# One transformer block: convolution, grouped attention, norms and gated feed-forward

A Trainium2 kernel in raw Bass, and a series of changes to it. Each change is traced through the code, then its result is given.

The kernel projects x through w_in tile by tile, runs convolution and attention for four KV heads, merges them, projects through w_out, normalises, and then runs a gated feed-forward and a second norm. Each w_in tile lands by DMA in one of two raw slots, ACT rounds it into w_hi, Pool writes the remainder into w_lo, and PE sums three products per 128-row block of it into a PSUM bank. A prologue transposes x into act_hi and act_lo and projects K and V into res (V by way of yc); the head loop then runs 24 units per KV head, with the score, transpose and value steps placed by STEPS. The engines are ordered only by counted semaphores: w_in_s, w_hi_s and w_lo_s for weights, unit_s and the copy counts for PSUM banks, and further counts for softmax, norms and output.

## The inputs

The reference program's inputs, by name, type and shape:

~~~text
x: float32 [1, 1024, 1024]
w_in: float32 [1, 1024, 6656]
conv_w: float32 [1, 3, 1024]
attn_sinks: float32 [1, 16]
w_out: float32 [1, 1024, 1024]
ln1_g: float32 [1, 1024]
ln1_b: float32 [1, 1024]
w_gate: float32 [1, 1024, 2816]
w_up: float32 [1, 1024, 2816]
w_down: float32 [1, 2816, 1024]
ln2_g: float32 [1, 1024]
ln2_b: float32 [1, 1024]
~~~

## The kernel

This version passes the check below. Parts that the changes do not touch are left out, as marked.

~~~python
from contextlib import ExitStack
import numpy as np
import concourse.bass as bass
from concourse import mybir
F32 = mybir.dt.float32
F32R = mybir.dt.float32r
ALU = mybir.AluOpType
ACT = mybir.ActivationFunctionType
AX_X = mybir.AxisListType.X
P = 128
D = 1024
S = 1024
DT = D // P
HALF = 512
HD = 64
NQ, NKV = 16, 4
G = NQ // NKV
NB = S // P
DFF = 2816
FT = DFF // P
NG = FT // 2
ALPHA = 2.0 ** 0.25
EPS = 1e-5
NEG = -1e30
SCALE = HD ** -0.5
COL_Q, COL_K, COL_V = 0, D, D + NKV * HD
COL_CB = COL_V + NKV * HD
COL_CC, COL_CH, COL_GC, COL_GA = (COL_CB + D * n for n in (1, 2, 3, 4))
PRO_TILES = 4
TILES = [("q", 0), ("q", 1), ("ga", 0), ("ga", 1)] + [(x, j) for j in (0, 1) for x in ("cc", "ch", "gc", "cb")]
PRO_UNITS = [(0, 0), (1, 0), (0, 1), (1, 1), (2, 0), (2, 1), (3, 0), (3, 1)]
NT = len(TILES)
IN_TILES = PRO_TILES + NKV * NT
OUT_TILES = 2 * DT
COLS = {"q": COL_Q, "ga": COL_GA, "cc": COL_CC, "ch": COL_CH, "cb": COL_CB, "gc": COL_GC}
def head_schedule():
    first = 4
    steps = []
    for u in range(2 * NT):
        v = u - first
        if v >= 2 and v % 2 == 0 and (v - 2) // 2 < NB:
            steps.append(("scores", (v - 2) // 2))
        steps.append(("unit", u))
        if v >= 3 and v % 2 == 1 and (v - 3) // 2 < NB:
            steps.append(("turn", (v - 3) // 2))
        if v >= 4 and v % 2 == 0 and (v - 4) // 2 < NB:
            steps.append(("values", (v - 4) // 2))
    return steps
STEPS = head_schedule()
WARM = [26, 4, 4, 4, 0]
LAST = [("unit", 0), ("rows", 0), ("unit", 1), ("silu", 0), ("rows", 1), ("unit", 2), ("rows", 2), ("unit", 3),
        ("silu", 1)] + [("rows", i) for i in range(3, NB)]
SOFT = 8
def turned(n, kb):
    return 0 if n == 0 else 2 * n - 1 + kb
NTURN = 2 * NB - 1
def build(nc, x, w_in, conv_w, sinks, w_out, ln1_g, ln1_b, w_gate, w_up, w_down, ln2_g, ln2_b, out):
    ctx = ExitStack()
    with ctx:
        def sem(name):
            return ctx.enter_context(nc.semaphore(name))
        def sb(stack, name, shape, dt=F32):
            return stack.enter_context(nc.sbuf_tensor(name, shape, dt))
# ... lines 64 to 135 left out
        ps = ctx.enter_context(nc.psum_tensor("ps", [P, 8, HALF], F32))
        SCORE, TURN, OUT = 3, 5, 7
# ... lines 138 to 170 left out
        def half(h):
            return slice(h * HALF, (h + 1) * HALF)
        def blk(n):
            return slice(n * P, (n + 1) * P)
        def fp(ap):
            return ap.bitcast(F32)
        def unit_bank(u):
            return u % 3
        def consumed(k, u):
            kind, j = TILES[u // 2]
            h = u % 2
            if kind == "q":
                return q_lo_s, 8 * k + 4 * j + 2 * h + 2
            if kind == "ga":
                return ga_s, 4 * k + 2 * j + h + 1
            if kind == "cc":
                return cc_s, 4 * k + 2 * j + h + 1
            if kind == "gc":
                return gc_s, 4 * k + 2 * j + h + 1
            return conv_s, 24 * k + 12 * j + (4 * h + 1 if kind == "ch" else 11 + h)
        def ffn_raw(s):
            return raw_b[:, s] if s < 2 else raw[:, s - 2] if s < 4 else raw_d[:, s - 4]
        def ffn_hi(s):
            return w_hi_b[:, s] if s < 2 else w_hi[:, s - 2] if s < 4 else wd_hi[:, s - 4]
        def ffn_lo(s):
            return w_lo_b[:, s] if s < 2 else w_lo[:, s - 2] if s < 4 else wd_lo[:, s - 4]
        def out_slot(v):
            return 4 + v % 2 if v in (10, 11, 14, 15) else 2 + v % 2
        def out_slot_free(v):
            return v - 1 if v < 10 else DT if v < 12 else v - 3
        def out_hi(v):
            hi = ffn_hi(out_slot(v))
            return hi if v not in (10, 11, 14, 15) else hi.rearrange("p (t c) -> p t c", c=P)
        def out_lo(v):
            lo = ffn_lo(out_slot(v))
            return lo if v not in (10, 11, 14, 15) else lo.rearrange("p (t c) -> p t c", c=P)
        OB = 4
        MEAN, VAR, INV = 6, 7, 5
        ROW_BANKS = [4, 6, 4, 6, 0, 2, 4, 6]
        def row_out(i):
            return raw_b[:, i % 4].rearrange("p t c -> p (t c)") if i % 4 < 2 else raw_d[:, i % 4 - 2]
        def row_banks(i):
            return ps[:, ROW_BANKS[i]:ROW_BANKS[i] + 2, :]
        @block.sync
        def _(sp):
            def load_w(tile_slot, w, col):
                src = w[0, :, bass.ds(col, P)].rearrange("(t p) c -> p t c", p=P)
                sp.dma_start(raw[:, tile_slot], src).then_inc(w_in_s[tile_slot], 16)
            for i in range(NB):
                sp.dma_start(xs[:, i, :], x[0, blk(i), :]).then_inc(x_in[i], 16)
                if i in (0, 3):
                    load_w(i // 3, w_in, COL_K + P * (i // 3))
            with nc.allow_non_contiguous_dma(reason="per-channel parameters, loaded once"):
                sp.dma_start(snk[:], sinks[0:1, :].partition_broadcast(P)).then_inc(params_in, 16)
                for t in range(3):
                    sp.dma_start(cw[:, :, t], conv_w[0, t].rearrange("(m p) -> p m", p=P)).then_inc(params_in, 16)
                for dst, src in ((lng, ln1_g), (lnb, ln1_b)):
                    sp.dma_start(dst[:], src[0].rearrange("(m p) -> p m", p=P)).then_inc(params_in, 16)
            for t in (2, 3):
                sp.wait_ge(w_lo_s, t - 1)
                load_w(t % 2, w_in, COL_V + P * (t - 2))
            with sp.Fori(0, NKV) as k:
                for i, (kind, j) in enumerate(TILES):
                    sp.wait_ge(w_lo_s, k * NT + (PRO_TILES + i - 1))
                    load_w(i % 2, w_in, k * (2 * P) + (COLS[kind] + P * j))
            def load_ffn(g, s):
                if s < 4:
                    w = (w_gate, w_up)[s % 2]
                    src = w[0, :, bass.ds(g * (2 * P) + P * (s // 2), P)].rearrange("(t p) c -> p t c", p=P)
                else:
                    src = w_down[0, bass.ds(g * (2 * P) + P * (s - 4), P), :]
                sp.dma_start(ffn_raw(s), src).then_inc(fw_in[s], 16)
            for v in range(OUT_TILES):
                sp.wait_ge(w_lo_s, IN_TILES + v - 1)
                load_w(v % 2, w_out, P * (v % DT))
                if v == DT:
                    sp.wait_ge(merge_s, 2 * NKV)
                    load_ffn(0, 0)
                    load_ffn(0, 1)
            for s in (2, 3):
                sp.wait_ge(w_lo_s, IN_TILES + OUT_TILES - 3 + s)
                load_ffn(0, s)
            sp.wait_ge(out_s, OUT_TILES)
            load_ffn(0, 4)
            load_ffn(0, 5)
            with sp.Fori(1, NG) as g:
                for s in range(6):
                    sp.wait_ge(fw_lo_s, g * 6 + (s - 5))
                    load_ffn(g, s)
            sp.wait_ge(scaled_s, 2 * DT)
            for n, row in enumerate((ln2_g, ln2_b)):
                sp.dma_start(ln2_rows[:, n, :], row[0:1, :].partition_broadcast(P)).then_inc(rows_in, 16)
            for i in range(NB - 1):
                sp.wait_ge(rout_s, i + 1)
                sp.dma_start(out[0, blk(i), :], row_out(i)).then_inc(stored[i % 4], 16)
            i = NB - 1
            for b, half_done in enumerate((rout_s, last_s)):
                sp.wait_ge(half_done, NB if b == 0 else 1)
                sp.dma_start(out[0, blk(i), half(b)], row_out(i)[:, half(b)]).then_inc(stored[i % 4], 16)
            for i in range(4):
                sp.wait_ge(stored[i], 16 * (NB // 4 + (i == 3)))
        @block.gpsimd
        def _(pool):
            pool.memset(ident[:], 0.0).then_inc(tables, 1)
            pool.wait_ge(tables, 1)
            pool.affine_select(out=ident[:], in_=ident[:], compare_op=ALU.not_equal, fill=1.0, base=0,
# ... lines 277 to 291 left out
            def low_part(count, slot):
                pool.wait_ge(w_hi_s, count)
                pool.tensor_tensor(w_lo[:, slot], raw[:, slot], fp(w_hi[:, slot]), ALU.subtract).then_inc(w_lo_s, 1)
            for t in range(6):
                low_part(t + 1, t % 2)
            def merge(k, h):
                pool.wait_ge(conv_s, k * 24 + (23 + h))
                pool.wait_ge(o_s, k * (3 * NB) + (3 * NB // 2) * (h + 1))
                both = res[:, bass.ds(k * 2, 2), half(h)]
                pool.tensor_tensor(both, both, tga[:, :, half(h)], ALU.add).then_inc(merge_s, 1)
            with pool.Fori(0, NKV) as k:
# ... lines 303 to 306 left out
                merge(k, 1)
            def ffn_low_part(g, s):
                pool.wait_ge(fw_hi_s, g * 6 + (s + 1))
                pool.tensor_tensor(ffn_lo(s), ffn_raw(s), fp(ffn_hi(s)), ALU.subtract).then_inc(fw_lo_s, 1)
            def channel_sum(q, m):
                if m == 0:
                    return
                pool.wait_ge(res_s, OB + DT * q + m + 1)
                first = res[:, 0, half(q)] if m == 1 else acc[:]
                if m == 1:
                    if q:
                        pool.wait_ge(stat_s, 1)
                else:
                    pool.wait_ge(acc_s, 7 * q + m - 1)
                pool.tensor_tensor(acc[:], first, res[:, m, half(q)], ALU.add).then_inc(acc_s, 1)
            def even_squares(q):
                for m in (2, 4, 6):
                    pool.wait_ge(sq_s, 8 * q + m + 1)
                    if m > 2:
                        pool.wait_ge(even_s, 3 * q + m // 2 - 1)
                    pool.tensor_tensor(sq_acc[:, 0], sq_acc[:, 0], sq[:, 0], ALU.add).then_inc(even_s, 1)
            def out_low_part(v):
                pool.wait_ge(w_hi_s, IN_TILES + v + 1)
                pool.tensor_tensor(out_lo(v), raw[:, v % 2], fp(out_hi(v)), ALU.subtract).then_inc(w_lo_s, 1)
            for v in range(DT):
                out_low_part(v + 2)
                channel_sum(0, v)
            for v in (10, 11):
                out_low_part(v)
            even_squares(0)
            for v in (12, 13):
                out_low_part(v)
            ffn_low_part(0, 0)
            for v in range(3):
                channel_sum(1, v)
            out_low_part(14)
            channel_sum(1, 3)
            ffn_low_part(0, 1)
            out_low_part(15)
            channel_sum(1, 4)
            channel_sum(1, 5)
            ffn_low_part(0, 2)
            channel_sum(1, 6)
            ffn_low_part(0, 3)
            channel_sum(1, 7)
            even_squares(1)
            ffn_low_part(0, 4)
            ffn_low_part(0, 5)
            with pool.Fori(1, NG) as g:
                for s in range(6):
                    ffn_low_part(g, s)
            pool.wait_ge(rows_in, 32)
            for i in range(NB):
# ... lines 360 to 364 left out
        def _(act):
            def high_part(landed, slot, free, count):
                act.wait_ge(w_in_s[slot], landed)
                if free is not None:
                    act.wait_ge(free, count)
                act.activation(w_hi[:, slot], raw[:, slot], ACT.Copy).then_inc(w_hi_s, 1)
            def x_high(i):
                act.wait_ge(x_turned, i + 1)
                st, cg = i // 2, i % 2
                act.activation(act_hi[:, 4 * cg:4 * cg + 4, blk(st)],
                               ps[:, 4 + i % 4, :].rearrange("p (c s) -> p c s", c=4), ACT.Copy).then_inc(x_hi_s, 1)
            for i in range(16):
                x_high(i)
                if i == 1:
                    high_part(16, 0, None, 0)
                if i == 7:
                    high_part(16, 1, None, 0)
            for n, (t, h) in enumerate(PRO_UNITS):
                act.wait_ge(unit_s, n + 1)
                bank = ps[:, unit_bank(n + 1), :]
                if t < 2:
                    act.wait_ge(x_lo_s, 16)
                    for e in range(2):
                        for to in range(2):
                            act.activation(res[to * HD:(to + 1) * HD, 2 * (2 * t + e), half(h)],
                                           bank[e * HD:(e + 1) * HD, :], ACT.Copy).then_inc(k_copied, 1)
                else:
                    i = n - 4
                    if i >= 2:
                        act.wait_ge(v_turned, i - 1)
                    act.activation(yc[:, half(i % 2)], bank, ACT.Copy).then_inc(v_copied, 1)
                if h == 1:
                    high_part(16 * ((t + 2) // 2 + 1), t % 2, unit_s, n + 1)
            act.wait_ge(v_kept, 8)
            with act.Fori(0, NKV) as k:
                act.activation(ks_hi[:], res[:, bass.ds(k * 2, 1), :].rearrange("p a s -> p (a s)"), ACT.Copy).then_inc(prep_act, 1)
                act.activation(vs[:, :, 0:HD],
                               res[:, bass.ds(k * 2 + 1, 1), 0:NB * HD].rearrange("p a (b d) -> p (a b) d", b=NB),
                               ACT.Copy).then_inc(prep_act, 1)
                for step, n in STEPS:
                    if step == "unit":
                        kind, j = TILES[n // 2]
                        h = n % 2
                        bank = ps[:, unit_bank(n), :]
                        done = k * (2 * NT) + (2 * PRO_TILES + n + 1)
                        if kind in ("q", "ga", "cc", "gc"):
                            act.wait_ge(unit_s, done)
                        if kind == "q":
                            for e in range(2):
                                rows = slice(e * HD, (e + 1) * HD)
                                act.activation(q_st[rows, 2 * j + e, half(h)], bank[rows, :],
                                               ACT.Copy).then_inc(q_hi_s, 1)
                        elif kind == "ga":
                            act.activation(tga[:, j, half(h)], bank, ACT.Tanh, scale=0.5).then_inc(ga_s, 1)
                        elif kind == "cc":
                            if j:
                                act.wait_ge(conv_s, k * 24 + 12)
                            act.activation(ccs[:, half(h)], bank, ACT.Copy).then_inc(cc_s, 1)
                        elif kind == "gc":
                            if j:
                                act.wait_ge(conv_s, k * 24 + 10)
                            act.activation(tgc[:, half(h)], bank, ACT.Tanh, scale=0.5).then_inc(gc_s, 1)
                        if h == 1:
                            i = n // 2
                            high_part(k * (16 * NT // 2) + 16 * ((PRO_TILES + i + 2) // 2 + 1), i % 2, unit_s, done)
                    elif step == "scores":
                        lo = P if n == 0 else 0
                        act.wait_ge(soft_s, k * (SOFT * NB) + (SOFT * n + 5))
                        act.activation(sink_e[:], sink_d[:], ACT.Exp).then_inc(exp_s, 1)
# ... lines 434 to 436 left out
                    elif step == "turn":
                        for kb in range(1 if n == 0 else 0, 2):
                            i = k * NTURN + (turned(n, kb) + 1)
                            act.wait_ge(turn_s, i)
                            act.activation(pt_hi[:, kb], ps[:, TURN + kb, :], ACT.Copy).then_inc(pt_hi_s, 1)
                    else:
                        act.wait_ge(values_s, k * NB + (n + 1))
                        if n:
                            act.wait_ge(o_s, k * (3 * NB) + 3 * n)
                        act.activation(o_lo[:], ps[HD:P, OUT, :], ACT.Copy).then_inc(olo_s, 1)
                act.wait_ge(merge_s, k * 2 + 1)
            for h in range(2):
                act.wait_ge(merge_s, 2 * (NKV - 1) + h + 1)
                for m in range(DT):
                    act.activation(m_hi[h][:, m], res[:, m, half(h)], ACT.Copy, scale=0.5).then_inc(m_hi_s, 1)
            def ffn_high_part(g, s, free, count):
                act.wait_ge(fw_in[s], (g + 1) * 16)
                act.wait_ge(free, count)
                act.activation(ffn_hi(s), ffn_raw(s), ACT.Copy).then_inc(fw_hi_s, 1)
            def squares(q, ms=range(DT)):
                for m in ms:
                    act.wait_ge(cen_s, 8 * q + m + 1)
                    if m >= 2 and 3 * q + (m - 2) // 2:
                        act.wait_ge((even_s, odd_s)[m % 2], 3 * q + (m - 2) // 2)
                    dst = sq_acc[:, m] if m < 2 else sq[:, m % 2]
                    act.activation(dst, res[:, m, half(q)], ACT.Square).then_inc(sq_s, 1)
            def root(q):
                act.wait_ge(stat_s, 3 * q + 2)
                act.activation(std[:], ps[:, VAR, 0:4], ACT.Sqrt, bias=eps[:]).then_inc(std_s, 1)
            def norm_high(q, ms):
                for m in ms:
                    act.wait_ge(norm_s, 8 * q + m + 1)
                    act.activation(act_hi[:, m, half(q)], res[:, m, half(q)], ACT.Identity,
                                   bias=lnb[:, m:m + 1]).then_inc(n_hi_s, 1)
            def out_high_part(v):
                act.wait_ge(w_in_s[v % 2], 16 * ((IN_TILES + v) // 2 + 1))
                act.wait_ge(out_s, out_slot_free(v))
                act.activation(out_hi(v), raw[:, v % 2], ACT.Copy).then_inc(w_hi_s, 1)
            act.wait_ge(params_in, 16 * 6)
            for v in range(2, 12):
                out_high_part(v)
            squares(0, range(4))
            out_high_part(12)
            squares(0, range(4, DT))
            out_high_part(13)
            root(0)
            ffn_high_part(0, 0, out_s, DT)
            out_high_part(14)
            norm_high(0, range(4))
            ffn_high_part(0, 1, out_s, DT)
            out_high_part(15)
            norm_high(0, range(4, DT))
            ffn_high_part(0, 2, out_s, 13)
            ffn_high_part(0, 3, out_s, 14)
            def silu(g, h, t):
                act.wait_ge(f_s, g * 8 + (4 * h + 2 * t + 1))
                if h:
                    act.wait_ge(hid_s, g * 12 + (3 * t + 1))
                act.activation(tanh_g[:, t], ps[:, 2 * t, :], ACT.Tanh, scale=0.5).then_inc(silu_s, 1)
                act.wait_ge(hid_s, g * 12 + (6 * h + 3 * t + 2))
                act.activation(hid_hi[:, t, half(h)], hid[:, t], ACT.Copy, scale=0.5).then_inc(silu_s, 1)
            squares(1)
            silu(0, 0, 0)
# ... lines 500 to 514 left out
            def row_centre(i):
                act.wait_ge(bn_s, 4 * i + 3)
                act.activation(std2[:, i % 2:i % 2 + 1], mv[:, i % 2, 1:2], ACT.Sqrt, bias=eps[:]).then_inc(std2_s, 1)
                act.wait_ge(bn_s, 4 * i + 4)
                if i >= 4:
                    act.wait_ge(stored[i % 4], 16 * (i // 4))
                for bs in ((0, 2),) if i < NB - 1 else ((0, 1), (1, 2)):
                    cols = slice(bs[0] * HALF, bs[1] * HALF)
                    act.activation(row_out(i)[:, cols].rearrange("p (b s) -> p b s", s=HALF),
                                   row_banks(i)[:, bs[0]:bs[1]], ACT.Identity,
                                   bias=neg_mean[:, i % 2:i % 2 + 1]).then_inc(rcen_s, 1)
# ... lines 526 to 531 left out
        def _(dve):
            dve.wait_ge(tables, 13)
            for i in range(16):
                dve.wait_ge(x_hi_s, i + 1)
                st, cg = i // 2, i % 2
                dst = (slice(None), slice(4 * cg, 4 * cg + 4), blk(st))
                dve.tensor_tensor(act_lo[dst], ps[:, 4 + i % 4, :].rearrange("p (c s) -> p c s", c=4),
                                  fp(act_hi[dst]), ALU.subtract).then_inc(x_lo_s, 1)
            for i in range(4):
                j, h = i // 2, i % 2
                dve.wait_ge(v_turned, i + 1)
                src = ps[:, 3 + i % 2, :].rearrange("p (b e d) -> p e b d", b=4, e=2)
                for e in range(2):
                    dst = res[:, 2 * (2 * j + e) + 1, 4 * HD * h:4 * HD * (h + 1)].rearrange("p (b d) -> p b d", b=4)
                    dve.tensor_copy(dst, src[:, e]).then_inc(v_kept, 1)
            dve.wait_ge(params_in, 16 * 6)
            with dve.Fori(0, NKV) as k:
                def prep_done(n):
                    dve.wait_ge(prep_dve, k * 9 + n)
                dve.wait_ge(prep_act, k * 2 + 1)
                dve.tensor_tensor(ks_lo[:], res[:, bass.ds(k * 2, 1), :].rearrange("p a s -> p (a s)"),
                                  fp(ks_hi[:]), ALU.subtract).then_inc(prep_dve, 1)
                dve.wait_ge(prep_act, k * 2 + 2)
                dve.tensor_tensor(vs[:, :, HD:2 * HD],
                                  res[:, bass.ds(k * 2 + 1, 1), 0:NB * HD].rearrange("p a (b d) -> p (a b) d", b=NB),
                                  fp(vs[:, :, 0:HD]), ALU.subtract).then_inc(prep_dve, 1)
                for g in range(G):
                    dve.scalar_tensor_tensor(out=bias[:, g], in0=negdist[:], scalar=slope[:, g:g + 1], in1=mask[:],
                                             op0=ALU.mult, op1=ALU.add).then_inc(prep_dve, 1)
                prep_done(6)
                dve.tensor_scalar(slope[:], slope[:], 2.0 ** (-8.0 * G / NQ), None, ALU.mult).then_inc(prep_dve, 1)
                dve.tensor_copy(snkc[:], snk[:, bass.ds(k * G, G)]).then_inc(prep_dve, 1)
                dve.tensor_copy(cwc[:], cw[:, bass.ds(k * 2, 2), :]).then_inc(prep_dve, 1)
                prep_done(9)
                def conv_done(j, n):
                    if 12 * j + n:
                        dve.wait_ge(conv_s, k * 24 + (12 * j + n))
                def unit(n):
# ... lines 570 to 580 left out
                    elif kind == "ch":
                        dve.wait_ge(unit_s, done)
                        dve.wait_ge(cc_s, k * 4 + (2 * j + h + 1))
                        conv_done(j, 4 * h)
# ... lines 585 to 599 left out
                    elif kind == "cb":
                        dve.wait_ge(unit_s, done)
                        conv_done(j, 10 + h)
                        dve.tensor_tensor(res[:, bass.ds(k * 2 + j, 1), cols].rearrange("p a s -> p (a s)"), bank,
                                          yc[:, cols], ALU.mult).then_inc(conv_s, 1)
                def soft_done(n, step):
                    if SOFT * n + step:
                        dve.wait_ge(soft_s, k * (SOFT * NB) + (SOFT * n + step))
                def softmax(n):
# ... lines 609 to 617 left out
                    soft_done(n, 3)
                    dve.tensor_scalar(neg_m[:], mx[:], -1.0, None, ALU.mult).then_inc(soft_s, 1)
                    dve.tensor_tensor(sink_d[:], snkc[:], mx[:], ALU.subtract).then_inc(soft_s, 1)
                def normalise(n):
                    lo = P if n == 0 else 0
                    dve.wait_ge(exp_s, k * (5 * NB) + (5 * n + 5))
                    dve.tensor_tensor(rden[:], rsum[:], sink_e[:], ALU.add).then_inc(soft_s, 1)
                    soft_done(n, 6)
                    dve.reciprocal(rden[:], rden[:]).then_inc(soft_s, 1)
                    soft_done(n, 7)
                    dve.tensor_tensor(prob[:, :, lo:], prob[:, :, lo:],
                                      rden[:].rearrange("p (g o) -> p g o", o=1).broadcast_to([P, G, 2 * P - lo]),
                                      ALU.mult).then_inc(soft_s, 1)
                def gate_attention(n):
                    def o_done(i):
                        if 3 * n + i:
                            dve.wait_ge(o_s, k * (3 * NB) + (3 * n + i))
# ... lines 635 to 638 left out
                    for e in range(2):
                        dve.tensor_tensor(o_sum[e * HD:(e + 1) * HD], o_ps[:, e], lo[:, e], ALU.add).then_inc(o_s, 1)
                    o_done(2)
                    dve.wait_ge(ga_s, k * 4 + 4)
# ... lines 643 to 660 left out
            def mixer_low(h, m):
                dve.wait_ge(m_hi_s, DT * h + m + 1)
                dve.scalar_tensor_tensor(out=m_lo[h][:, m], in0=res[:, m, half(h)], scalar=0.5,
                                         in1=fp(m_hi[h][:, m]), op0=ALU.mult, op1=ALU.subtract).then_inc(m_lo_s, 1)
            def x_sum(h, m):
                dve.wait_ge(m_lo_s, DT * h + m + 1)
                dve.tensor_tensor(res[:, m, half(h)], fp(act_hi[:, m, half(h)]), fp(act_lo[:, m, half(h)]),
                                  ALU.add).then_inc(xsum_s, 1)
            def centre(q):
                def odd_squares(m):
                    dve.wait_ge(sq_s, 8 * q + m + 1)
                    if m > 3:
                        dve.wait_ge(odd_s, 3 * q + m // 2 - 1)
                    dve.tensor_tensor(sq_acc[:, 1], sq_acc[:, 1], sq[:, 1], ALU.add).then_inc(odd_s, 1)
# ... lines 675 to 682 left out
            def invert(q):
                dve.wait_ge(std_s, q + 1)
                dve.reciprocal(inv[:], std[:]).then_inc(inv_s, 1)
            def norm_low(q, m):
                dve.wait_ge(n_hi_s, 8 * q + m + 1)
                dve.scalar_tensor_tensor(out=act_lo[:, m, half(q)], in0=res[:, m, half(q)], scalar=lnb[:, m:m + 1],
                                         in1=fp(act_hi[:, m, half(q)]), op0=ALU.add,
                                         op1=ALU.subtract).then_inc(n_lo_s, 1)
            def normalise_half(q, ms):
                dve.wait_ge(stat_s, 3 * q + 3)
                dve.wait_ge(sq_s, 8 * q + 8)
                for m in ms:
                    tile = res[:, m, half(q)]
                    dve.scalar_tensor_tensor(out=tile, in0=tile, scalar=lng[:, m:m + 1], in1=ps[:, INV, :],
                                             op0=ALU.mult, op1=ALU.mult).then_inc(norm_s, 1)
                    if m > ms[0]:
                        norm_low(q, m - 1)
                norm_low(q, ms[-1])
            def scale_residual(q):
                dve.wait_ge(n_lo_s, 8 * q + 8)
                for m in range(DT):
                    dve.tensor_scalar(res[:, m, half(q)], res[:, m, half(q)], lnb[:, m:m + 1], ALPHA,
                                      ALU.add, ALU.mult).then_inc(scaled_s, 1)
            dve.memset(acc[:], 0.0).then_inc(res_s, OB)
            for m in range(DT):
                mixer_low(0, m)
            for v in range(OUT_TILES):
                h, m = v // DT, v % DT
                if h == 0:
                    x_sum(0, m)
                dve.wait_ge(out_s, v + 1)
                dve.wait_ge(xsum_s, DT * 2 if h else 2 * m + 1)
                dve.scalar_tensor_tensor(out=res[:, m, half(h)], in0=res[:, m, half(h)], scalar=ALPHA,
                                         in1=ps[:, v % OB, :], op0=ALU.mult, op1=ALU.add).then_inc(res_s, 1)
                if h == 0:
                    mixer_low(1, m)
                    x_sum(1, m)
                if v == DT + 1:
                    dve.wait_ge(res_s, OB + DT)
                    centre(0)
                if v == DT + 3:
# ... lines 724 to 728 left out
            def hidden(g, h, t):
# ... lines 730 to 738 left out
                dve.scalar_tensor_tensor(out=hid_lo[:, t, half(h)], in0=hid[:, t], scalar=0.5,
                                         in1=fp(hid_hi[:, t, half(h)]), op0=ALU.mult,
                                         op1=ALU.subtract).then_inc(hid_s, 1)
            dve.wait_ge(res_s, OB + OUT_TILES)
            centre(1)
            hidden(0, 0, 0)
# ... lines 745 to 749 left out
            def add_down(g, v):
                h, m = v // DT, v % DT
                dve.wait_ge(d_s, g * 16 + (v + 1))
                dve.tensor_tensor(res[:, m, half(h)], res[:, m, half(h)], ps[:, 4 + v % 4, :],
                                  ALU.add).then_inc(add_s, 1)
# ... lines 755 to 763 left out
            def row_stats(i):
                k = i % 2
                for b in range(2):
                    dve.wait_ge(ot_s, 2 * i + b + 1)
                    dve.bn_stats(bn[:, k, b], row_banks(i)[:, b]).then_inc(bn_s, 1)
                dve.wait_ge(bn_s, 4 * i + 2)
                dve.bn_aggr(mv[:, k], bn[:, k].rearrange("p b s -> p (b s)")).then_inc(bn_s, 1)
                dve.wait_ge(bn_s, 4 * i + 3)
                dve.tensor_scalar(neg_mean[:, k:k + 1], mv[:, k, 0:1], -1.0, None, ALU.mult).then_inc(bn_s, 1)
            def row_scale(i):
                k = i % 2
                dve.wait_ge(std2_s, i + 1)
                dve.reciprocal(inv2[:, k:k + 1], std2[:, k:k + 1]).then_inc(inv2_s, 1)
                dve.wait_ge(inv2_s, i + 1)
                for b in range(1 if i < NB - 1 else 2):
                    cols = slice(0, D) if i < NB - 1 else half(b)
                    dve.wait_ge(rcen_s, i + b + 1)
                    dve.scalar_tensor_tensor(out=row_out(i)[:, cols], in0=row_out(i)[:, cols],
                                             scalar=inv2[:, k:k + 1], in1=ln2_rows[:, 0, cols], op0=ALU.mult,
                                             op1=ALU.mult).then_inc(rgam_s, 1)
# ... lines 784 to 794 left out
        def _(pe):
            def product(bank, w_h, w_l, a_hi, a_lo, tiles, ready=None):
                for t in range(tiles):
                    if ready is not None:
                        ready(t)
                    pe.matmul(bank, w_h(t), a_hi(t), start=(t == 0), stop=False)
                    pe.matmul(bank, w_h(t), a_lo(t), start=False, stop=False)
                    last = pe.matmul(bank, w_l(t), a_hi(t), start=False, stop=(t == tiles - 1))
                return last
            def project(slot, h, bank, ready=None):
                return product(ps[:, bank, :], lambda t: w_hi[:, slot, t], lambda t: w_lo[:, slot, t],
                               lambda t: act_hi[:, t, half(h)], lambda t: act_lo[:, t, half(h)], DT, ready)
            pe.wait_ge(tables, 2)
            def warm_up(n):
                for _ in range(n):
                    pe.transpose(ps[:, 3, 0:P], ident[:], ident[:])
            def turn_x(i):
                st, cg = i // 2, i % 2
                pe.wait_ge(x_in[st], 16)
                if i >= 4:
                    pe.wait_ge(x_lo_s, i - 3)
                for c in range(4):
                    last = pe.transpose(ps[:, 4 + i % 4, blk(c)], xs[:, st, blk(4 * cg + c)], ident[:])
                last.then_inc(x_turned, 1)
            def turn_v(i):
                pe.wait_ge(v_copied, i + 1)
                if i >= 2:
                    pe.wait_ge(v_kept, 2 * (i - 1))
                for b in range(4):
                    last = pe.transpose(ps[:, 3 + i % 2, blk(b)], yc[:, (i % 2) * HALF + b * P:(i % 2) * HALF + (b + 1) * P],
                                        ident[:])
                last.then_inc(v_turned, 1)
            def weave(at, ready=None):
                def hook(t):
                    if ready is not None:
                        ready(t)
                    if t in at:
                        at[t]()
                return hook
            warm_up(WARM[0])
            for i in range(8):
                turn_x(i)
                if i % 2:
                    warm_up(WARM[1 + i // 2])
            turns = [{4: lambda: turn_x(8), 5: lambda: turn_x(9), 7: lambda: turn_x(10)},
                     {0: lambda: turn_x(11), 2: lambda: turn_x(12), 3: lambda: turn_x(13),
                      5: lambda: turn_x(14), 6: lambda: turn_x(15)}]
            for n, (t, h) in enumerate(PRO_UNITS):
                pe.wait_ge(w_lo_s, t + 1)
                if n >= 3:
                    if n - 3 < 4:
                        pe.wait_ge(k_copied, 4 * (n - 2))
                    else:
                        pe.wait_ge(v_copied, n - 6)
                hook = weave(turns[n] if n < 2 else {},
                             (lambda c: pe.wait_ge(x_lo_s, 7 + c // 4)) if n == 0 else None)
                if n > 0:
                    pe.wait_ge(x_lo_s, 16 if h else 8)
                project(t % 2, h, unit_bank(n + 1), hook).then_inc(unit_s, 1)
                if n >= 5:
                    turn_v(n - 5)
            turn_v(3)
            pe.wait_ge(v_kept, 8)
            with pe.Fori(0, NKV) as k:
                for step, n in STEPS:
                    if step == "unit":
                        if n % 2 == 0:
                            pe.wait_ge(w_lo_s, k * NT + (PRO_TILES + n // 2 + 1))
                        if n == 2:
                            pe.wait_ge(prep_dve, k * 9 + 1)
                        if n >= 3:
                            pe.wait_ge(*consumed(k, n - 3))
                        project((n // 2) % 2, n % 2, unit_bank(n)).then_inc(unit_s, 1)
                    elif step == "scores":
                        if n == 0:
# ... lines 870 to 900 left out
                pe.wait_ge(o_s, k * (3 * NB) + (3 * NB - 1))
            def mean(q):
                pe.wait_ge(acc_s, 7 * (q + 1))
                pe.matmul(ps[:, MEAN, :], mean_of[:], acc[:], start=True, stop=True).then_inc(stat_s, 1)
            def variance(q):
                pe.wait_ge(even_s, 3 * (q + 1))
                pe.wait_ge(odd_s, 3 * (q + 1))
                for b in range(4):
                    for part in range(2):
                        last = pe.matmul(ps[:, VAR, b:b + 1], sq_acc[:, part, blk(b)], mean_of[:, 0:1],
                                         start=(part == 0), stop=(part == 1))
                last.then_inc(stat_s, 1)
            def spread(q):
                pe.wait_ge(inv_s, q + 1)
                for b in range(4):
                    last = pe.matmul(ps[:, INV, blk(b)], inv[:, b:b + 1].broadcast_to([P, P]), ident[:],
                                     start=True, stop=True)
                last.then_inc(stat_s, 1)
            def project_out(h, v, w, bank, at={}):
                pe.wait_ge(w_lo_s, v + (IN_TILES + 1))
                pe.wait_ge(res_s, v + 1)
                return product(ps[:, bank, :], lambda t: out_hi(w)[:, t], lambda t: out_lo(w)[:, t],
                               lambda t: m_hi[h][:, t], lambda t: m_lo[h][:, t], DT,
                               weave(at, lambda t: pe.wait_ge(m_lo_s, DT * h + t + 1))).then_inc(out_s, 1)
            with pe.Fori(0, DT // OB) as i:
                for e in range(OB):
                    project_out(0, i * OB + e, e, e)
            for v in range(DT, 2 * DT):
                project_out(1, v, v, v % OB, {DT + 1: {0: lambda: mean(0)}, DT + 3: {4: lambda: variance(0)},
                                              DT + 4: {2: lambda: spread(0)}}.get(v, {}))
            def gate_up(g, h, s, ready=None):
                if h == 0:
                    pe.wait_ge(fw_lo_s, g * 6 + (s + 1))
                w_h, w_l = ffn_hi(s), ffn_lo(s)
                product(ps[:, s, :], lambda t: w_h[:, t], lambda t: w_l[:, t],
                        lambda t: act_hi[:, t, half(h)], lambda t: act_lo[:, t, half(h)], DT,
                        ready).then_inc(f_s, 1)
            def down(g, h, m):
                v = h * DT + m
                if m == 0:
                    pe.wait_ge(fw_lo_s, g * 6 + 6)
                    pe.wait_ge(hid_s, g * 12 + 6 * (h + 1))
                if v >= 4:
                    pe.wait_ge(add_s, g * 16 + (v - 3))
                product(ps[:, 4 + v % 4, :], lambda t: wd_hi[:, t, blk(m)], lambda t: wd_lo[:, t, blk(m)],
                        lambda t: hid_hi[:, t, half(h)], lambda t: hid_lo[:, t, half(h)], 2).then_inc(d_s, 1)
            head_hooks = {0: {4: lambda: mean(1)}, 2: {1: lambda: variance(1), 5: lambda: spread(1)}}
            for s in range(4):
                pe.wait_ge(res_s, OUT_TILES + s + 1)
                gate_up(0, 0, s, weave(head_hooks.get(s, {}),
                                       (lambda t: pe.wait_ge(n_lo_s, t + 1)) if s == 0 else None))
            def second_half(g, s):
                pe.wait_ge(hid_s, g * 12 + (3 * (s // 2) + 1 + s % 2))
                gate_up(g, 1, s, (lambda t: pe.wait_ge(n_lo_s, DT + t + 1)) if s == 0 else None)
            with pe.Fori(0, NG - 1) as g:
                for s in range(4):
# ... lines 957 to 986 left out
_INS = ["x", "w_in", "conv_w", "attn_sinks", "w_out", "ln1_g", "ln1_b", "w_gate", "w_up", "w_down", "ln2_g", "ln2_b"]
def kernel(**inputs):
# ... lines 989 to 992 left out
    for name in _INS:
        a = np.ascontiguousarray(inputs[name])
        arrays[f"in_{name}"] = a
        args.append(nc.dram_tensor(f"in_{name}", a.shape, mybir.dt.from_np(a.dtype), kind="ExternalInput").ap())
    out = nc.dram_tensor("out", (1, S, D), F32, kind="ExternalOutput").ap()
# ... lines 998 to 1001 left out
~~~

## The check

Each version is built for the chip and then run in the instruction-level simulator with its race detector on. The run must end, and the outputs must be finite and agree with the reference within bounds. A version can fail by a data race (a PSUM bank conflict among them), a semaphore race, a deadlock, NaN or inf, wrong values, a read of memory that it has not written, or a refusal by the build. The simulator fills memory that was never written with NaN and refuses most reads of bytes that still belong to an earlier tile.

## Change 1, to the kernel above

~~~diff
--- before.py
+++ after.py
@@ -28,7 +28,6 @@
 COL_CC, COL_CH, COL_GC, COL_GA = (COL_CB + D * n for n in (1, 2, 3, 4))
 PRO_TILES = 4
 TILES = [("q", 0), ("q", 1), ("ga", 0), ("ga", 1)] + [(x, j) for j in (0, 1) for x in ("cc", "ch", "gc", "cb")]
-PRO_UNITS = [(0, 0), (1, 0), (0, 1), (1, 1), (2, 0), (2, 1), (3, 0), (3, 1)]
 NT = len(TILES)
 IN_TILES = PRO_TILES + NKV * NT
 OUT_TILES = 2 * DT
@@ -373,13 +372,14 @@
                 st, cg = i // 2, i % 2
                 act.activation(act_hi[:, 4 * cg:4 * cg + 4, blk(st)],
                                ps[:, 4 + i % 4, :].rearrange("p (c s) -> p c s", c=4), ACT.Copy).then_inc(x_hi_s, 1)
-            for i in range(16):
+            for i in range(8):
                 x_high(i)
-                if i == 1:
-                    high_part(16, 0, None, 0)
-                if i == 7:
-                    high_part(16, 1, None, 0)
-            for n, (t, h) in enumerate(PRO_UNITS):
+            high_part(16, 0, None, 0)
+            for i in range(8, 16):
+                x_high(i)
+            high_part(16, 1, None, 0)
+            for n in range(2 * PRO_TILES):
+                t, h = n // 2, n % 2
                 act.wait_ge(unit_s, n + 1)
                 bank = ps[:, unit_bank(n + 1), :]
                 if t < 2:
@@ -805,9 +805,6 @@
                 return product(ps[:, bank, :], lambda t: w_hi[:, slot, t], lambda t: w_lo[:, slot, t],
                                lambda t: act_hi[:, t, half(h)], lambda t: act_lo[:, t, half(h)], DT, ready)
             pe.wait_ge(tables, 2)
-            def warm_up(n):
-                for _ in range(n):
-                    pe.transpose(ps[:, 3, 0:P], ident[:], ident[:])
             def turn_x(i):
                 st, cg = i // 2, i % 2
                 pe.wait_ge(x_in[st], 16)
@@ -824,33 +821,21 @@
                     last = pe.transpose(ps[:, 3 + i % 2, blk(b)], yc[:, (i % 2) * HALF + b * P:(i % 2) * HALF + (b + 1) * P],
                                         ident[:])
                 last.then_inc(v_turned, 1)
-            def weave(at, ready=None):
-                def hook(t):
-                    if ready is not None:
-                        ready(t)
-                    if t in at:
-                        at[t]()
-                return hook
-            warm_up(WARM[0])
             for i in range(8):
                 turn_x(i)
-                if i % 2:
-                    warm_up(WARM[1 + i // 2])
-            turns = [{4: lambda: turn_x(8), 5: lambda: turn_x(9), 7: lambda: turn_x(10)},
-                     {0: lambda: turn_x(11), 2: lambda: turn_x(12), 3: lambda: turn_x(13),
-                      5: lambda: turn_x(14), 6: lambda: turn_x(15)}]
-            for n, (t, h) in enumerate(PRO_UNITS):
+            for n in range(2 * PRO_TILES):
+                t, h = n // 2, n % 2
+                if n == 1:
+                    for i in range(8, 16):
+                        turn_x(i)
                 pe.wait_ge(w_lo_s, t + 1)
+                pe.wait_ge(x_lo_s, 16 if h else 8)
                 if n >= 3:
                     if n - 3 < 4:
                         pe.wait_ge(k_copied, 4 * (n - 2))
                     else:
                         pe.wait_ge(v_copied, n - 6)
-                hook = weave(turns[n] if n < 2 else {},
-                             (lambda c: pe.wait_ge(x_lo_s, 7 + c // 4)) if n == 0 else None)
-                if n > 0:
-                    pe.wait_ge(x_lo_s, 16 if h else 8)
-                project(t % 2, h, unit_bank(n + 1), hook).then_inc(unit_s, 1)
+                project(t % 2, h, unit_bank(n + 1)).then_inc(unit_s, 1)
                 if n >= 5:
                     turn_v(n - 5)
             turn_v(3)
@@ -916,6 +901,13 @@
                     last = pe.matmul(ps[:, INV, blk(b)], inv[:, b:b + 1].broadcast_to([P, P]), ident[:],
                                      start=True, stop=True)
                 last.then_inc(stat_s, 1)
+            def weave(at, ready=None):
+                def hook(t):
+                    if ready is not None:
+                        ready(t)
+                    if t in at:
+                        at[t]()
+                return hook
             def project_out(h, v, w, bank, at={}):
                 pe.wait_ge(w_lo_s, v + (IN_TILES + 1))
                 pe.wait_ge(res_s, v + 1)
~~~

The change runs the prologue units in plain tile order, drops the PE warm-up transposes and the woven turns, issues turn_x(8) to turn_x(15) together before the second unit, and regroups the x_high and high_part calls. Two things are to be checked: whether the waits on x_lo_s, x_turned and w_lo_s form no cycle, and whether w_hi, raw and each PSUM bank are free when rewritten.

PE first issues `turn_x(0)` to `turn_x(7)`. Unit 0 waits for w_lo_s 1 and x_lo_s 8; of ACT these need only `x_high(0)` to `x_high(7)` and `high_part(16, 0, None, 0)`, which ACT issues ahead of `x_high(8)`. `turn_x(8)` to `turn_x(15)` then ask for x_lo_s 5 to 12, each raised by a block turned four calls earlier, and x_lo_s 16 opens unit 1. Unit 2's w_lo_s 2 follows `x_high(15)`, whose turn PE issued before unit 1. Every wait points backwards, so there is no cycle.

With `t, h = n // 2, n % 2`, tile t serves units 2t and 2t + 1. The `high_part` at h == 1 waits for unit_s n + 1 = 2t + 2, so both reads of that w_hi slot are over. SP reloads raw slot t % 2 after w_lo_s t - 1, the low part of tile t - 2.

Bank (n + 1) % 3 returns after three units. Units 3 to 6 wait for k_copied 4, 8, 12 and 16, unit 7 for v_copied 1: the copies of units 0 to 4. `turn_x(i)` reuses its bank after x_lo_s i - 3.

Verdict: it passes the check.

Result: the version passed the check.

## Change 2, on top of change 1

This one passes the check and is taken as given; a later change starts from it.

~~~diff
--- before.py
+++ after.py
@@ -46,7 +46,6 @@
             steps.append(("values", (v - 4) // 2))
     return steps
 STEPS = head_schedule()
-WARM = [26, 4, 4, 4, 0]
 LAST = [("unit", 0), ("rows", 0), ("unit", 1), ("silu", 0), ("rows", 1), ("unit", 2), ("rows", 2), ("unit", 3),
         ("silu", 1)] + [("rows", i) for i in range(3, NB)]
 SOFT = 8
@@ -215,10 +214,12 @@
             def load_w(tile_slot, w, col):
                 src = w[0, :, bass.ds(col, P)].rearrange("(t p) c -> p t c", p=P)
                 sp.dma_start(raw[:, tile_slot], src).then_inc(w_in_s[tile_slot], 16)
-            for i in range(NB):
+            for i in range(4):
                 sp.dma_start(xs[:, i, :], x[0, blk(i), :]).then_inc(x_in[i], 16)
-                if i in (0, 3):
-                    load_w(i // 3, w_in, COL_K + P * (i // 3))
+            load_w(0, w_in, COL_K)
+            for i in range(4, NB):
+                sp.dma_start(xs[:, i, :], x[0, blk(i), :]).then_inc(x_in[i], 16)
+            load_w(1, w_in, COL_K + P)
             with nc.allow_non_contiguous_dma(reason="per-channel parameters, loaded once"):
                 sp.dma_start(snk[:], sinks[0:1, :].partition_broadcast(P)).then_inc(params_in, 16)
                 for t in range(3):
~~~

## Change 3, to the kernel above

~~~diff
--- before.py
+++ after.py
@@ -341,14 +341,14 @@
                 channel_sum(1, v)
             out_low_part(14)
             channel_sum(1, 3)
-            ffn_low_part(0, 1)
             out_low_part(15)
             channel_sum(1, 4)
+            ffn_low_part(0, 1)
             channel_sum(1, 5)
             ffn_low_part(0, 2)
             channel_sum(1, 6)
+            channel_sum(1, 7)
             ffn_low_part(0, 3)
-            channel_sum(1, 7)
             even_squares(1)
             ffn_low_part(0, 4)
             ffn_low_part(0, 5)
@@ -393,10 +393,12 @@
                     if i >= 2:
                         act.wait_ge(v_turned, i - 1)
                     act.activation(yc[:, half(i % 2)], bank, ACT.Copy).then_inc(v_copied, 1)
-                if h == 1:
+                if (t, h) in ((0, 1), (1, 1), (2, 1)):
                     high_part(16 * ((t + 2) // 2 + 1), t % 2, unit_s, n + 1)
             act.wait_ge(v_kept, 8)
             with act.Fori(0, NKV) as k:
+                high_part(k * (16 * NT // 2) + 16 * ((PRO_TILES + 1) // 2 + 1), 1, unit_s,
+                          k * (2 * NT) + 2 * PRO_TILES)
                 act.activation(ks_hi[:], res[:, bass.ds(k * 2, 1), :].rearrange("p a s -> p (a s)"), ACT.Copy).then_inc(prep_act, 1)
                 act.activation(vs[:, :, 0:HD],
                                res[:, bass.ds(k * 2 + 1, 1), 0:NB * HD].rearrange("p a (b d) -> p (a b) d", b=NB),
@@ -482,9 +484,9 @@
             root(0)
             ffn_high_part(0, 0, out_s, DT)
             out_high_part(14)
+            out_high_part(15)
             norm_high(0, range(4))
             ffn_high_part(0, 1, out_s, DT)
-            out_high_part(15)
             norm_high(0, range(4, DT))
             ffn_high_part(0, 2, out_s, 13)
             ffn_high_part(0, 3, out_s, 14)
@@ -926,8 +928,8 @@
                 for e in range(OB):
                     project_out(0, i * OB + e, e, e)
             for v in range(DT, 2 * DT):
-                project_out(1, v, v, v % OB, {DT + 1: {0: lambda: mean(0)}, DT + 3: {4: lambda: variance(0)},
-                                              DT + 4: {2: lambda: spread(0)}}.get(v, {}))
+                project_out(1, v, v, v % OB, {DT + 1: {0: lambda: mean(0)}, DT + 3: {7: lambda: variance(0)},
+                                              DT + 4: {4: lambda: spread(0)}}.get(v, {}))
             def gate_up(g, h, s, ready=None):
                 if h == 0:
                     pe.wait_ge(fw_lo_s, g * 6 + (s + 1))
~~~

The change moves the prologue's last high_part to the head of the ACT loop, moves output tile 15 and channel_sum(1, 7) earlier, and moves the variance(0) and spread(0) hooks later. Two things are to be checked: whether each weight tile gets exactly one high_part, so that w_hi_s matches Pool's counts, and whether the reordered out_s, stat_s and w_lo_s waits can all be met.

The prologue calls at (0, 1), (1, 1) and (2, 1) round tiles 2, 3 and 4, and the loop head at k = 0 rounds tile 5. Inside the loop `if h == 1:` still fires for all twelve i. At k = 0, i = 11 waits for 16 * ((4 + 11 + 2) // 2 + 1) = 144 on w_in_s[1]: tile 17, increment 18 of w_hi_s. The head of k = 1 waits for 96 + 48 = 144 on the same slot: tile 17 again, increment 19.

SP loads tile 19 into `raw[:, 1]` (k = 1, i = 3) once w_lo_s is 12 + 6 = 18. That count does not include ACT's second read of raw, and the read asks for no transfer beyond 144. The read and the next DMA write of the slot are unordered, which is a data race.

The repeats at k = 1, 2 and 3 also leave w_hi_s three too high for `out_low_part`, but that stands after the loop, so the race is met first. The second place lies there too: `out_high_part(15)` asks for out_s 12, which v = 0 to 11 supply before `spread(0)`.

Verdict: it fails with a data race.

Result: the version failed with a data race.

~~~text
RaceCondition: Single-core race (core 0)
READ(raw) without proper synchronization with prior op WRITE(raw) that updates w_landed1 to 160, but this READ only waited on w_landed1 >= 144. The prior op is SDMA packets on HWDGE queue of SP (qSPDynamicHW) engines 0,1,2,3,4,5,6,7,8,9,10,11,12,13,14,15 (#33 on engine 0).
Prior Instruction I-110 :  SP DMACopy out=[dt.float32@raw_set+1024:[[2048, 128], [128, 8], [1, 128]], R64[SP_bcreg0_lo:SP_bcreg0_hi]] in=[dt.float32@in_w_in_set:R[SP_tmp_108][[6656, 128], [851968, 8], [1, 128]], R64[SP_bcreg0_lo:SP_bcreg0_hi]] queue=qSPDynamicHW mode=Copy oob_is_err=True cce_op=AluOpType.bypass single_packet=False ant_dge_precooked=True  update:S[w_landed1]+=16
[cut]
~~~

## Change 4, on top of change 2

~~~diff
--- before.py
+++ after.py
@@ -704,7 +704,7 @@
                 for m in range(DT):
                     dve.tensor_scalar(res[:, m, half(q)], res[:, m, half(q)], lnb[:, m:m + 1], ALPHA,
                                       ALU.add, ALU.mult).then_inc(scaled_s, 1)
-            dve.memset(acc[:], 0.0).then_inc(res_s, OB)
+            dve.memset(inv[:], 0.0).then_inc(res_s, OB)
             for m in range(DT):
                 mixer_low(0, m)
             for v in range(OUT_TILES):
@@ -806,6 +806,9 @@
                 return product(ps[:, bank, :], lambda t: w_hi[:, slot, t], lambda t: w_lo[:, slot, t],
                                lambda t: act_hi[:, t, half(h)], lambda t: act_lo[:, t, half(h)], DT, ready)
             pe.wait_ge(tables, 2)
+            def warm_up(n):
+                for _ in range(n):
+                    pe.transpose(ps[:, 3, 0:P], ident[:], ident[:])
             def turn_x(i):
                 st, cg = i // 2, i % 2
                 pe.wait_ge(x_in[st], 16)
~~~

The change points the DVE memset that adds OB to res_s at inv instead of acc, and defines a PE helper warm_up that is not called. Two things are to be checked: whether acc is fully written by channel_sum before anything reads it, and whether inv holds no live data at the memset and is ordered before the reciprocal in invert.

`channel_sum(q, 0)` returns at once. At m == 1 its first operand is `res[:, 0, half(q)]` and it writes all of `acc[:]`, so acc is only an output there. From m = 2 on it reads acc after `pool.wait_ge(acc_s, 7 * q + m - 1)`, which counts the earlier sums. `mean(q)` reads acc after acc_s 7 * (q + 1), all seven sums of that half. No printed read of acc needs the memset's zeros.

The printed accesses to inv are `dve.reciprocal(inv[:], std[:])` in `invert` and the matmuls of `spread`, which wait for inv_s q + 1 and so read the reciprocal. The memset still raises res_s by OB = 4. `project_out` for v = 0 waits for res_s 1, and the next res_s increment needs out_s 1, so only the memset's completion can open it. `invert(0)` waits for std_s 1; `root(0)` gives that after stat_s 2, from `mean(0)` and `variance(0)` inside later output tiles. The memset is thus complete before the reciprocal writes.

`warm_up` is defined and never called, so it emits nothing.

Verdict: it passes the check.

Result: the version passed the check.

## Change 5, to the kernel above

This one passes the check and is taken as given; later changes start from it.

~~~diff
--- before.py
+++ after.py
@@ -341,14 +341,14 @@
                 channel_sum(1, v)
             out_low_part(14)
             channel_sum(1, 3)
-            ffn_low_part(0, 1)
             out_low_part(15)
             channel_sum(1, 4)
+            ffn_low_part(0, 1)
             channel_sum(1, 5)
             ffn_low_part(0, 2)
             channel_sum(1, 6)
+            channel_sum(1, 7)
             ffn_low_part(0, 3)
-            channel_sum(1, 7)
             even_squares(1)
             ffn_low_part(0, 4)
             ffn_low_part(0, 5)
@@ -393,10 +393,12 @@
                     if i >= 2:
                         act.wait_ge(v_turned, i - 1)
                     act.activation(yc[:, half(i % 2)], bank, ACT.Copy).then_inc(v_copied, 1)
-                if h == 1:
+                if (t, h) in ((0, 1), (1, 1), (2, 1)):
                     high_part(16 * ((t + 2) // 2 + 1), t % 2, unit_s, n + 1)
             act.wait_ge(v_kept, 8)
             with act.Fori(0, NKV) as k:
+                high_part(k * (16 * NT // 2) + 16 * ((PRO_TILES + 1) // 2 + 1), 1, unit_s,
+                          k * (2 * NT) + 2 * PRO_TILES)
                 act.activation(ks_hi[:], res[:, bass.ds(k * 2, 1), :].rearrange("p a s -> p (a s)"), ACT.Copy).then_inc(prep_act, 1)
                 act.activation(vs[:, :, 0:HD],
                                res[:, bass.ds(k * 2 + 1, 1), 0:NB * HD].rearrange("p a (b d) -> p (a b) d", b=NB),
@@ -424,7 +426,7 @@
                             if j:
                                 act.wait_ge(conv_s, k * 24 + 10)
                             act.activation(tgc[:, half(h)], bank, ACT.Tanh, scale=0.5).then_inc(gc_s, 1)
-                        if h == 1:
+                        if h == 1 and n < 2 * NT - 1:
                             i = n // 2
                             high_part(k * (16 * NT // 2) + 16 * ((PRO_TILES + i + 2) // 2 + 1), i % 2, unit_s, done)
                     elif step == "scores":
@@ -448,6 +450,8 @@
             for h in range(2):
                 act.wait_ge(merge_s, 2 * (NKV - 1) + h + 1)
                 for m in range(DT):
+                    if (h, m) == (0, 1):
+                        high_part(16 * ((IN_TILES + 1) // 2 + 1), 1, unit_s, 2 * IN_TILES)
                     act.activation(m_hi[h][:, m], res[:, m, half(h)], ACT.Copy, scale=0.5).then_inc(m_hi_s, 1)
             def ffn_high_part(g, s, free, count):
                 act.wait_ge(fw_in[s], (g + 1) * 16)
@@ -482,9 +486,9 @@
             root(0)
             ffn_high_part(0, 0, out_s, DT)
             out_high_part(14)
+            out_high_part(15)
             norm_high(0, range(4))
             ffn_high_part(0, 1, out_s, DT)
-            out_high_part(15)
             norm_high(0, range(4, DT))
             ffn_high_part(0, 2, out_s, 13)
             ffn_high_part(0, 3, out_s, 14)
@@ -926,8 +930,8 @@
                 for e in range(OB):
                     project_out(0, i * OB + e, e, e)
             for v in range(DT, 2 * DT):
-                project_out(1, v, v, v % OB, {DT + 1: {0: lambda: mean(0)}, DT + 3: {4: lambda: variance(0)},
-                                              DT + 4: {2: lambda: spread(0)}}.get(v, {}))
+                project_out(1, v, v, v % OB, {DT + 1: {0: lambda: mean(0)}, DT + 3: {7: lambda: variance(0)},
+                                              DT + 4: {4: lambda: spread(0)}}.get(v, {}))
             def gate_up(g, h, s, ready=None):
                 if h == 0:
                     pe.wait_ge(fw_lo_s, g * 6 + (s + 1))
~~~

## Change 6, on top of change 5

~~~diff
--- before.py
+++ after.py
@@ -219,7 +219,7 @@
             for i in range(NB):
                 sp.dma_start(xs[:, i, :], x[0, blk(i), :]).then_inc(x_in[i], 16)
                 if i in (0, 3):
-                    load_w(i // 3, w_in, COL_K + P * (i // 3))
+                    load_w(i // 3, w_in, COL_V + P * (i // 3))
             with nc.allow_non_contiguous_dma(reason="per-channel parameters, loaded once"):
                 sp.dma_start(snk[:], sinks[0:1, :].partition_broadcast(P)).then_inc(params_in, 16)
                 for t in range(3):
@@ -228,7 +228,7 @@
                     sp.dma_start(dst[:], src[0].rearrange("(m p) -> p m", p=P)).then_inc(params_in, 16)
             for t in (2, 3):
                 sp.wait_ge(w_lo_s, t - 1)
-                load_w(t % 2, w_in, COL_V + P * (t - 2))
+                load_w(t % 2, w_in, COL_K + P * (t - 2))
             with sp.Fori(0, NKV) as k:
                 for i, (kind, j) in enumerate(TILES):
                     sp.wait_ge(w_lo_s, k * NT + (PRO_TILES + i - 1))
@@ -383,19 +383,19 @@
                 act.wait_ge(unit_s, n + 1)
                 bank = ps[:, unit_bank(n + 1), :]
                 if t < 2:
-                    act.wait_ge(x_lo_s, 16)
+                    if n >= 2:
+                        act.wait_ge(v_turned, n - 1)
+                    act.activation(yc[:, half(n % 2)], bank, ACT.Copy).then_inc(v_copied, 1)
+                else:
+                    j = t - 2
                     for e in range(2):
                         for to in range(2):
-                            act.activation(res[to * HD:(to + 1) * HD, 2 * (2 * t + e), half(h)],
+                            act.activation(res[to * HD:(to + 1) * HD, 2 * (2 * j + e), half(h)],
                                            bank[e * HD:(e + 1) * HD, :], ACT.Copy).then_inc(k_copied, 1)
-                else:
-                    i = n - 4
-                    if i >= 2:
-                        act.wait_ge(v_turned, i - 1)
-                    act.activation(yc[:, half(i % 2)], bank, ACT.Copy).then_inc(v_copied, 1)
                 if (t, h) in ((0, 1), (1, 1), (2, 1)):
                     high_part(16 * ((t + 2) // 2 + 1), t % 2, unit_s, n + 1)
             act.wait_ge(v_kept, 8)
+            act.wait_ge(k_copied, 16)
             with act.Fori(0, NKV) as k:
                 high_part(k * (16 * NT // 2) + 16 * ((PRO_TILES + 1) // 2 + 1), 1, unit_s,
                           k * (2 * NT) + 2 * PRO_TILES)
@@ -542,7 +542,7 @@
                 dve.tensor_tensor(act_lo[dst], ps[:, 4 + i % 4, :].rearrange("p (c s) -> p c s", c=4),
                                   fp(act_hi[dst]), ALU.subtract).then_inc(x_lo_s, 1)
             for i in range(4):
-                j, h = i // 2, i % 2
+                j, h = PRO_UNITS[i]
                 dve.wait_ge(v_turned, i + 1)
                 src = ps[:, 3 + i % 2, :].rearrange("p (b e d) -> p e b d", b=4, e=2)
                 for e in range(2):
@@ -847,23 +847,24 @@
                 pe.wait_ge(w_lo_s, t + 1)
                 if n >= 3:
                     if n - 3 < 4:
-                        pe.wait_ge(k_copied, 4 * (n - 2))
+                        pe.wait_ge(v_copied, n - 2)
                     else:
-                        pe.wait_ge(v_copied, n - 6)
+                        pe.wait_ge(k_copied, 4 * (n - 6))
                 hook = weave(turns[n] if n < 2 else {},
                              (lambda c: pe.wait_ge(x_lo_s, 7 + c // 4)) if n == 0 else None)
                 if n > 0:
                     pe.wait_ge(x_lo_s, 16 if h else 8)
                 project(t % 2, h, unit_bank(n + 1), hook).then_inc(unit_s, 1)
-                if n >= 5:
-                    turn_v(n - 5)
-            turn_v(3)
-            pe.wait_ge(v_kept, 8)
+                if 1 <= n < 5:
+                    turn_v(n - 1)
+            pe.wait_ge(k_copied, 8)
             with pe.Fori(0, NKV) as k:
                 for step, n in STEPS:
                     if step == "unit":
                         if n % 2 == 0:
                             pe.wait_ge(w_lo_s, k * NT + (PRO_TILES + n // 2 + 1))
+                        if n in (1, 2):
+                            pe.wait_ge(k_copied, 8 + 4 * n)
                         if n == 2:
                             pe.wait_ge(prep_dve, k * 9 + 1)
                         if n >= 3:
~~~

The change projects V before K in the prologue, exchanging the loads, ACT copies and PE waits, and moves turn_v earlier. Two things are to be checked: whether the v_copied and k_copied counts free each unit_bank before PE rewrites it, into the main loop, and whether yc, PSUM banks 3 and 4 and the V columns of res are each used in the order PRO_UNITS gives.

V now fills units 0 to 3 and K units 4 to 7, and unit n writes bank (n + 1) % 3. Units 3 to 6 wait for v_copied 1 to 4, the yc copies of units 0 to 3; unit 7 waits for k_copied 4, unit 4's four copies. The loop's units 0, 1 and 2 take banks 0, 1 and 2 from prologue units 5, 6 and 7 and wait for k_copied 8, 12 and 16. ACT waits for 16 before `ks_hi` reads res.

PRO_UNITS gives V as (0, 0), (1, 0), (0, 1), (1, 1). ACT fills yc half n % 2, from n = 2 after v_turned n - 1, when `turn_v(n - 2)` has read it. DVE takes `j, h = PRO_UNITS[i]`, so planes and columns match.

`turn_v(0)` follows unit 1, whose hook issues `turn_x(15)`, so ACT can reach its first copy. `turn_v(1)` writes bank 4 after unit 2's x_lo_s 16; `turn_v(2)` and `turn_v(3)` wait for v_kept 2 and 4. The first "scores" step follows unit 2's prep_dve wait, which rests on ACT's v_kept 8.

Verdict: it passes the check.

Result: the version passed the check.
